# A change to a kernel

A Trainium2 kernel in Tile for eight cores. Each change is traced through the code before it is run; then its result is given, and at the end why.

## The inputs

From the reference program:

~~~python
D_MODEL = 1024
BATCH = 1
SEQ = 1024
DEPTH = 1
CTX_LEN = 256
GRID_W = 64
D_CONV = 1024
CONV_W = 3
N_HEADS = 8
DK = 64
DV = 128
D_MLSTM = N_HEADS * DV
D_FF = 4 * D_MODEL
CHUNK = 128
N_DIR = 2
N_BRANCH = 2
EPS = 1e-6
STATE_SPLITS = (N_HEADS * DK, D_MLSTM, N_DIR * N_HEADS, N_DIR * N_HEADS)
REST_SPLITS = (N_HEADS * DK, D_MLSTM, D_CONV, D_CONV, D_CONV, N_BRANCH * D_MODEL)
COL_SPLITS = STATE_SPLITS + REST_SPLITS
D_IN = sum(COL_SPLITS)
N_STATE_COLS = sum(STATE_SPLITS)
COL_OFFSETS = tuple(np.cumsum(COL_SPLITS)[:-1].tolist())
STATE_OFFSETS = tuple(np.cumsum(STATE_SPLITS)[:-1].tolist())
F_GATE_OFFSET = N_HEADS * DK + D_MLSTM + N_DIR * N_HEADS
kernel_name = "hybrid_conv_mlstm_prefix_dit"
_drawn_inputs = setup_float32
def setup_float32(seed: int = 0) -> dict:
    key = jax.random.key(0)
    ks = jax.random.split(key, 20)
    def nrm(k, shape, s):
        return jax.random.normal(k, shape, jnp.float32) * s
    b_in = nrm(ks[7], (DEPTH, D_IN), 0.02)
    b_in = b_in.at[:, F_GATE_OFFSET:F_GATE_OFFSET + N_DIR * N_HEADS].add(
        jnp.tile(jnp.linspace(3.0, 6.0, N_HEADS), N_DIR))
    return {
        "x": nrm(ks[0], (BATCH, SEQ, D_MODEL), 1.0),
        "c": nrm(ks[1], (BATCH, D_MODEL), 1.0),
        "ctx": nrm(ks[2], (BATCH, CTX_LEN, D_MODEL), 1.0),
        "c_ctx": nrm(ks[3], (D_MODEL,), 1.0),
        "w_mod": nrm(ks[4], (DEPTH, D_MODEL, 6 * D_MODEL), 0.5 * D_MODEL ** -0.5),
        "b_mod": nrm(ks[5], (DEPTH, 6 * D_MODEL), 0.02),
        "norm1_w": 1.0 + nrm(ks[6], (DEPTH, D_MODEL), 0.02),
        "w_in": nrm(ks[8], (DEPTH, D_MODEL, D_IN), D_MODEL ** -0.5),
        "b_in": b_in,
        "conv_w": nrm(ks[9], (DEPTH, CONV_W, D_CONV), 0.5),
        "mlstm_norm_w": 1.0 + nrm(ks[10], (DEPTH, D_MLSTM), 0.02),
        "w_conv_out": nrm(ks[11], (DEPTH, D_CONV, D_MODEL), D_CONV ** -0.5),
        "w_mlstm_out": nrm(ks[12], (DEPTH, D_MLSTM, D_MODEL), D_MLSTM ** -0.5),
        "w_out": nrm(ks[13], (DEPTH, D_MODEL, D_MODEL), D_MODEL ** -0.5),
        "norm2_w": 1.0 + nrm(ks[14], (DEPTH, D_MODEL), 0.02),
        "w_ff1": nrm(ks[15], (DEPTH, D_MODEL, D_FF), D_MODEL ** -0.5),
        "w_ff2": nrm(ks[16], (DEPTH, D_FF, D_MODEL), D_FF ** -0.5),
        "final_norm_w": 1.0 + nrm(ks[17], (D_MODEL,), 0.02),
    }
def setup_float32(seed=0):
    import zlib
    import numpy as np
    out = dict(_drawn_inputs(seed))
    spreads = {}
    factors = {'ctx': 24.792,
     'c_ctx': 27.344,
     'norm1_w': 6.798,
     'mlstm_norm_w': 64.0,
     'norm2_w': 48.784,
     'final_norm_w': 8.045,
     'w_mlstm_out': 3.082}
    for name, (base, spread) in spreads.items():
        noise = np.random.default_rng([zlib.crc32(name.encode()), seed]).standard_normal(out[name].shape)
        drawn = base * np.exp(spread * noise) if base else spread * noise
        out[name] = __import__('jax').numpy.asarray(drawn.astype(out[name].dtype))
    for name, factor in factors.items():
        out[name] = (out[name] * factor).astype(out[name].dtype)
    return out
def setup_inputs():
    return {k: jnp.asarray(v).astype(jnp.bfloat16) for k, v in setup_float32(0).items()}
~~~

## The kernel

This version passes the check below. Parts that the changes do not touch are left out, as marked.

~~~python
from contextlib import ExitStack
from concourse import bass, mybir
from concourse.libnrt import PhysicalAddress, get_dma_mask_from_physical, logical_to_physical_core_id
from concourse.kernels.custom_comms.mesh import tile_mesh_allgather_device, tile_mesh_alltoall_device
F32 = mybir.dt.float32
BF16 = mybir.dt.bfloat16
ACT = mybir.ActivationFunctionType
ALU = mybir.AluOpType
P = 128
T = 1024
D = 1024
KD = 8
EPS = 1e-6
BIG = -1.0e30
GROUPS = [list(range(8))]
# ... lines 16 to 24 left out
def kernel(tc, ins, outs):
# ... lines 26 to 30 left out
    pid = nc.partition_id()
    with ExitStack() as es:
# ... lines 33 to 37 left out
        cst = pool("cst")
        big = pool("big")
        wp = pool("wp", 5)
        rot = pool("rot", 2)
        sm = pool("sm", 2)
        dram = es.enter_context(tc.tile_pool(name="dram", bufs=1, space=bass.MemoryType.DRAM))
        ps_mm = es.enter_context(tc.psum_pool(name="ps_mm", bufs=4))
        ps_tr = es.enter_context(tc.psum_pool(name="ps_tr", bufs=2))
        ps_sm = es.enter_context(tc.psum_pool(name="ps_sm", bufs=2))
# ... lines 47 to 50 left out
        def smt(shape, dt=F32, name="sm"):
            return ps_sm.tile(shape, dt, name=name, tag="sm")
        cv = cst.tile([16, P], BF16, name="cv")
        wmod1 = big.tile([P, KD, 2, P], BF16, name="wmod1", tag="wmod1")
        wm_v = w_mod.rearrange("(k p) (s d) -> p k s d", p=P, d=D)
        for s in range(2):
            nc.sync.dma_start(out=wmod1[:, :, s, :], in_=wm_v[:, :, s, bass.ds(pid * P, P)])
        nc.scalar.dma_start(out=cv[0:8, :], in_=c.rearrange("o (k p) -> (o k) p", p=P))
        nc.scalar.dma_start(out=cv[8:16, :], in_=c_ctx.rearrange("(k p) -> k p", p=P))
        bi_v = b_in[:, 2080:8224].rearrange("o (s d) -> o s d", d=D)
# ... lines 61 to 63 left out
        nc.scalar.dma_start(out=br[:, 64:128], in_=b_in[:, bass.ds(pid * 64, 64)])
        nc.scalar.dma_start(out=br[:, 128:256], in_=b_in[:, bass.ds(pid * P + 512, P)])
        nc.scalar.dma_start(out=bg[:], in_=b_in[:, 1536:1568])
        nc.scalar.dma_start(out=br[:, 0:64], in_=b_in[:, bass.ds(pid * 64 + 1568, 64)])
        nc.scalar.dma_start(out=br[:, 260:388], in_=b_in[:, bass.ds(pid * P + 2080, P)])
        xst = big.tile([P, 10, D], BF16, name="xst", tag="xst")
# ... lines 70 to 72 left out
        wr0 = big.tile([P, KD, 388], BF16, name="wr0", tag="wr0")
        wg = big.tile([P, KD, 32], BF16, name="wg")
        wmrg = big.tile([P, KD, 2, P], BF16, name="wmrg", tag="wmrg")
        wcv = big.tile([P, KD, 3, P], BF16, name="wcv", tag="wcv")
        wi_v = w_in.rearrange("(k p) n -> p k n", p=P)
        w6 = w_in[:, 2080:8224].rearrange("(k p) (s d) -> p k s d", p=P, d=D)
        load_x(0)
        load_x(1)
        nc.sync.dma_start(out=wr0[:, :, 64:128], in_=wi_v[:, :, bass.ds(pid * 64, 64)])
# ... lines 82 to 89 stand in the diff
                 for hf in range(2) for kq in range(4)]
        wts = []
        slots = [wp.tile([P, KD, 512], BF16, name=f"ws{i}", tag=f"ws{i}", bufs=1)[:] for i in range(5)]
        def stream(n=1):
            for _ in range(n):
                if len(wts) < len(srcs):
                    t = slots[len(wts) % NSLOT]
                    nc.sync.dma_start(out=t, in_=srcs[len(wts)])
                    wts.append(t)
        identf = cst.tile([P, P], F32, name="identf")
        nc.gpsimd.memset(identf[:], 0.0)
        nc.gpsimd.affine_select(out=identf[:], in_=identf[:], compare_op=ALU.not_equal, fill=1.0, base=0,
                                pattern=[[-1, P]], channel_multiplier=1)
        identb = cst.tile([P, P], BF16, name="identb")
        nc.gpsimd.tensor_copy(out=identb[:], in_=identf[:])
        onesb = cst.tile([1, P], BF16, name="onesb")
        nc.gpsimd.memset(onesb[:], 1.0)
# ... lines 107 to 109 left out
        bm_v = b_mod.rearrange("o (s d) -> o s d", d=D)
        nc.gpsimd.dma_start(out=bm_row[:], in_=bm_v[:, 0:2, bass.ds(pid * P, P)])
        vec = cst.tile([23, P], BF16, name="vec")
        nc.gpsimd.dma_start(out=vec[0:8, :], in_=ins["norm1_w"][:, :].rearrange("o (k p) -> (o k) p", p=P))
        nc.gpsimd.dma_start(out=vec[8:16, :], in_=ins["norm2_w"][:, :].rearrange("o (k p) -> (o k) p", p=P))
        nc.gpsimd.dma_start(out=vec[16:19, :], in_=ins["conv_w"][0])
        nc.gpsimd.dma_start(out=vec[19:20, :], in_=ins["mlstm_norm_w"][:, :])
        nc.gpsimd.dma_start(out=vec[20:23, :], in_=bi_v[0, 1:4, bass.ds(pid * P, P)])
        def rsqrt(dst, ss, n, scale):
            t = sm.tile([P, n], F32, name="rs_t", tag="rs_t")
            nc.gpsimd.tensor_scalar(out=t[:], in0=ss, scalar1=scale, scalar2=EPS, op0=ALU.mult, op1=ALU.add)
            nc.gpsimd.tensor_tensor(out=dst, in0=t[:], in1=halfneg[:, 0:n], op=ALU.pow)
        ps_v = trt([P, 16], BF16, name="ps_v")
        nc.tensor.transpose(ps_v[:], cv[:], identb[0:16, 0:16])
# ... lines 124 to 128 left out
        nc.vector.tensor_scalar(out=hv[:], in0=ct[:], scalar1=0.5, scalar2=None, op0=ALU.mult)
        st = cst.tile([P, 2, KD], BF16, name="st")
# ... lines 131 to 136 left out
        m1_last = nc.tensor.matmul(ps_m1[:], lhsT=onesb[:, 0:2], rhs=bm_row[:].rearrange("o s d -> o (s d)"), start=False, stop=True)
# ... lines 138 to 140 left out
        tile_mesh_allgather_device(tc, m1r[:], m1s[:], "R a f -> S (R a) f", replica_groups=GROUPS)
        nc.gpsimd.dma_start(out=bmg[:], in_=bi_v[:, 4:6, bass.ds(pid * P, P)])
        bm2_row = cst.tile([1, 4, P], BF16, name="bm2_row")
        nc.gpsimd.dma_start(out=bm2_row[:], in_=bm_v[:, 2:6, bass.ds(pid * P, P)])
        gate_dma = nc.sync.dma_start(out=wg[:], in_=wi_v[:, :, 1536:1568])
        tc.add_manual_dep(gate_dma.ins, m1_last.ins.name, mybir.DependencyInfo(mybir.DependencyClass.Sync, mybir.DependencyReason.DATA))
        nc.sync.dma_start(out=wr0[:, :, 0:64], in_=wi_v[:, :, bass.ds(pid * 64 + 1568, 64)])
        load_x(2)
        load_x(3)
        nc.sync.dma_start(out=wr0[:, :, 260:388], in_=w6[:, :, 0, bass.ds(pid * P, P)])
        for i in range(4, 10):
            load_x(i)
        for s in range(3):
            nc.sync.dma_start(out=wcv[:, :, s, :], in_=w6[:, :, 1 + s, bass.ds(pid * P, P)])
        for s in range(2):
            nc.sync.dma_start(out=wmrg[:, :, s, :], in_=w6[:, :, 4 + s, bass.ds(pid * P, P)])
        wmod2 = big.tile([P, KD, 4, P], BF16, name="wmod2", tag="wmod2")
        for s in range(4):
            nc.sync.dma_start(out=wmod2[:, :, s, :], in_=wm_v[:, :, 2 + s, bass.ds(pid * P, P)])
        xo = big.tile([P, D], BF16, name="xo")
        nc.sync.dma_start(out=xo[:], in_=x[bass.ds(pid * P, P), :])
        fw = cst.tile([P, D], BF16, name="fw")
        nc.sync.dma_start(out=fw[:], in_=ins["final_norm_w"][:].rearrange("(o d) -> o d", o=1).to_broadcast([P, D]))
        stream(5)
        zsb = big.tile([P, 4096], BF16, name="zsb", tag="zsb")[:, 0:3840].rearrange("p (i b c) -> p i b c", i=10, b=2)
        qT = big.tile([P, 8, P], BF16, name="qT", tag="m2")
# ... lines 167 to 169 left out
                                pattern=[[1, P]], channel_multiplier=1)
        onesf = cst.tile([64, P], F32, name="onesf")
        nc.gpsimd.memset(onesf[:], 1.0)
        hsel = cst.tile([1, 2, P], F32, name="hsel")
        nc.gpsimd.memset(hsel[:], 0.0)
# ... lines 175 to 188 stand in the diff
        MR = cst.tile([1, 2, 2, 32], F32, name="MR")
        nc.gpsimd.memset(MR[:], 0.0)
# ... lines 191 to 199 stand in the diff
        def sumsq(i):
            junk = rot.tile([P, D], BF16, name="junk", tag="junk", bufs=1)
            nc.scalar.activation(junk[:], xst[:, i, :], ACT.Square, accum_out=ss[:, i:i + 1])
        def tok_T(i):
            tp = trt([P, KD, P], BF16, name="tp")
            for k in range(KD):
                nc.tensor.transpose(tp[:, k], xst[:, i, k * P:(k + 1) * P], identb[:])
            if i % 3 == 2:
                nc.scalar.copy(out=xT[:, :, i * P:(i + 1) * P], in_=tp[:])
            else:
                nc.vector.tensor_copy(out=xT[:, :, i * P:(i + 1) * P], in_=tp[:])
        for i in range(2):
            tok_T(i)
# ... lines 213 to 218 stand in the diff
        nc.vector.tensor_copy(out=vt[:], in_=ps_w[:])
        nc.vector.tensor_copy(out=wr0[:, :, 256:260],
                              in_=wg[:].rearrange("p k (g h) -> p k g h", h=8)[:, :, :, bass.ds(pid, 1)].rearrange("p k g h -> p k (g h)"))
        nc.vector.tensor_copy(out=br[:, 256:260],
                              in_=bg[:].rearrange("p (g h) -> p g h", h=8)[:, :, bass.ds(pid, 1)].rearrange("p g h -> p (g h)"))
        nc.vector.tensor_scalar(out=wr0[:, :, 64:128], in0=wr0[:, :, 64:128], scalar1=0.125, scalar2=None, op0=ALU.mult)
        nc.vector.tensor_scalar(out=br[:, 64:128], in0=br[:, 64:128], scalar1=0.125, scalar2=None, op0=ALU.mult)
        ps_mt = smt([P, 2, 16], name="ps_mt")
        for s in range(2):
            nc.tensor.matmul(ps_mt[:, s], lhsT=m1r[:, s * P:(s + 1) * P], rhs=identf[0:16, 0:16], start=True, stop=True)
# ... lines 229 to 231 left out
        for a in range(2):
            nc.vector.scalar_tensor_tensor(out=scl[:, a], in0=modc[:, 1, :, a], scalar=1.0, in1=vt[:, 0:8],
                                           op0=ALU.add, op1=ALU.mult)
# ... lines 235 to 239 left out
        for a, dst, go, lo in ((1, wc, 192, 64), (0, wx, 256, 0)):
            gf = sm.tile([P, KD, 4], F32, name="gf", tag="gf")
            nc.vector.tensor_mul(out=gf[:], in0=wr0[:, :, 256:260], in1=scl[:, a, :].unsqueeze(2).to_broadcast([P, KD, 4]))
            nc.vector.tensor_copy(out=dst[:, :, go:go + 4], in_=gf[:])
            nc.vector.tensor_sub(out=dst[:, :, go + 4:go + 8], in0=gf[:], in1=dst[:, :, go:go + 4])
            for k in range(KD):
                nc.vector.tensor_scalar(out=dst[:, k, 0:256 - lo], in0=wr0[:, k, lo:256], scalar1=scl[:, a, k:k + 1], scalar2=None, op0=ALU.mult)
        cb = []
        for a, lo, hi in ((1, 64, 260), (0, 0, 388)):
            pc = mmt([P, 388], name="pcb")
            for k in range(KD):
                nc.tensor.matmul(pc[:, lo:hi], lhsT=shb[:, 0, k, a:a + 1].to_broadcast([P, P]), rhs=wr0[:, k, lo:hi], start=(k == 0), stop=False)
            for k in range(KD):
                nc.tensor.matmul(pc[:, 256:260], lhsT=shb[:, 1, k, a:a + 1].to_broadcast([P, P]), rhs=wr0[:, k, 256:260], start=False, stop=False)
            nc.tensor.matmul(pc[:, lo:hi], lhsT=onesb[:], rhs=br[:, lo:hi], start=False, stop=True)
            t = cst.tile([P, hi - lo], F32, name=f"cb{a}")
            nc.scalar.copy(out=t[:], in_=pc[:, lo:hi])
            cb.insert(0, t)
        cbx, cbc = cb
        for k in range(KD):
            nc.vector.tensor_scalar(out=wx[:, k, 264:392], in0=wr0[:, k, 260:388], scalar1=scl[:, 0, k:k + 1], scalar2=None, op0=ALU.mult)
        graw = cst.tile([P, 10, 8], F32, name="graw")
        to1 = big.tile([P, 8, P], BF16, name="to1")
        def proj_in(i):
            psA = mmt([P, 392], name="psA")
            r = rstd[:, i:i + 1]
            if i < 2:
                for k in range(KD):
                    nc.tensor.matmul(psA[:, 64:264], lhsT=xT[:, k, i * P:(i + 1) * P], rhs=wc[:, k, :], start=(k == 0), stop=(k == 7))
                nc.vector.scalar_tensor_tensor(out=zsb[:, i, 0, 64:128], in0=psA[:, 64:128], scalar=r, in1=cbc[:, 0:64], op0=ALU.mult, op1=ALU.add)
                nc.vector.scalar_tensor_tensor(out=zsb[:, i, 1, 0:128], in0=psA[:, 128:256], scalar=r, in1=cbc[:, 64:192], op0=ALU.mult, op1=ALU.add)
                nc.vector.tensor_copy(out=graw[:, i, :], in_=psA[:, 256:264])
                return
            for k in range(KD):
                nc.tensor.matmul(psA[:], lhsT=xT[:, k, i * P:(i + 1) * P], rhs=wx[:, k, :], start=(k == 0), stop=(k == 7))
            nc.vector.tensor_copy(out=graw[:, i, :], in_=psA[:, 256:264])
            nc.vector.scalar_tensor_tensor(out=zsb[:, i, :, 0:128], in0=psA[:, 0:256].rearrange("p (b c) -> p b c", b=2), scalar=r,
                                           in1=cbx[:, 0:256].rearrange("p (b c) -> p b c", b=2), op0=ALU.mult, op1=ALU.add)
            tt = sm.tile([P, P], F32, name="tt", tag="tt")
            nc.vector.scalar_tensor_tensor(out=tt[:], in0=psA[:, 264:392], scalar=r, in1=cbx[:, 260:388], op0=ALU.mult, op1=ALU.add)
# ... lines 280 to 283 left out
        def qk_T(g):
            tq = trt([P, 2, 4, P], BF16, name="tq")
            for n in range(4):
                nc.tensor.transpose(tq[:, 0, n], zsb[:, 2 + 4 * g + n, 0, 0:128], identb[:])
            for n in range(4):
                nc.tensor.transpose(tq[:, 1, n], zsb[:, 2 + 4 * g + n, 0, 64:192], identb[:])
            nc.vector.tensor_copy(out=qT[0:64, 4 * g:4 * g + 4, :], in_=tq[0:64, 0])
            nc.scalar.copy(out=kqT[:, 4 * g:4 * g + 4, :], in_=tq[:, 1])
        for i in range(4, 7):
# ... lines 293 to 304 stand in the diff
        proj_in(4)
        tok_T(6)
        proj_in(5)
        tok_T(7)
        q_copy(0)
# ... lines 310 to 314 left out
        slots += [wl1[:, 0, :, 0:512], wl1[:, 1, :, 0:512]]
        stream(2)
        proj_in(8)
        qk_T(0)
        pcc = smt([P, 3], name="pcc")
        for s in range(3):
            for k in range(KD):
                nc.tensor.matmul(pcc[:, s:s + 1], lhsT=wcv[:, k, s, :], rhs=shb[:, 0, k, 0:1], start=(k == 0), stop=(k == 7))
        cc3 = cst.tile([P, 3], F32, name="cc3")
        nc.vector.tensor_add(out=cc3[:], in0=pcc[:], in1=vt[:, 20:23])
        for k in range(KD):
            nc.vector.tensor_scalar(out=wcv[:, k], in0=wcv[:, k], scalar1=scl[:, 0, k:k + 1], scalar2=None, op0=ALU.mult)
        snd_ag = big.tile([P, 8, 3, P], BF16, name="snd_ag")
        rcv_ag = big.tile([P, 8, 3, P], BF16, name="rcv_ag")
        rB = big.tile([P, 2, 512], F32, name="rB", tag="rB")
        conv_ps = {}
        def rstd_rows(hh):
            pr = mmt([P, 4, P], name="pr")
            for n in range(4):
                for v in range(2):
                    nc.tensor.matmul(pr[:, n], lhsT=rh[:, v, hh * 4 + n:hh * 4 + n + 1].to_broadcast([P, P]), rhs=identb[:],
                                     start=(v == 0), stop=(v == 1))
            nc.scalar.copy(out=rB[:, hh], in_=pr[:].rearrange("p n t -> p (n t)"))
        def conv_mm(hh, s):
            pc = mmt([P, 512], name="pc")
            for k in range(KD):
                nc.tensor.matmul(pc[:], lhsT=wcv[:, k, s, :], rhs=xT[:, k, 256 + hh * 512:256 + hh * 512 + 512], start=(k == 0), stop=(k == 7))
            t = rot.tile([P, 512], BF16, name="ct", tag=f"ct{s}")
            nc.vector.tensor_mul(out=t[:], in0=pc[:], in1=rB[:, hh])
            conv_ps[hh, s] = t
        def conv_fin(hh):
            gcs = rot.tile([P, 512], BF16, name="gcs", tag="gcs", bufs=1)
            nc.scalar.activation(gcs[:], conv_ps[hh, 1][:], ACT.Identity, bias=cc3[:, 1:2])
            u = rot.tile([P, 8, 64], BF16, name="u", tag="u", bufs=1)
            nc.vector.scalar_tensor_tensor(out=u[:].rearrange("p r w -> p (r w)"), in0=conv_ps[hh, 0][:], scalar=cc3[:, 0:1], in1=gcs[:],
                                           op0=ALU.add, op1=ALU.mult)
            a2 = rot.tile([P, 8, 64], F32, name="a2", tag="junk", bufs=1)
            nc.scalar.activation(a2[:], u[:], ACT.Copy, scale=vt[:, 17:18])
            nc.vector.scalar_tensor_tensor(out=a2[:, :, 1:64], in0=u[:, :, 0:63], scalar=vt[:, 16:17], in1=a2[:, :, 1:64], op0=ALU.mult, op1=ALU.add)
            nc.vector.scalar_tensor_tensor(out=a2[:, :, 0:63], in0=u[:, :, 1:64], scalar=vt[:, 18:19], in1=a2[:, :, 0:63], op0=ALU.mult, op1=ALU.add)
            gbs = rot.tile([P, 512], BF16, name="gbs", tag="gbs", bufs=1)
            nc.scalar.activation(gbs[:], conv_ps[hh, 2][:], ACT.Identity, bias=cc3[:, 2:3])
            nc.gpsimd.tensor_mul(out=snd_ag[:, hh * 4:(hh + 1) * 4, 0, :], in0=gbs[:].rearrange("p (s t) -> p s t", t=P),
                                 in1=a2[:].rearrange("p (s r) w -> p s (r w)", s=4))
        def merge_const():
            pm = mmt([P, 256], name="pm")
            for k in range(KD):
                nc.tensor.matmul(pm[:], lhsT=shb[:, 0, k, 0:1].to_broadcast([P, P]), rhs=wmrg[:, k].rearrange("p s d -> p (s d)"), start=(k == 0), stop=False)
            nc.tensor.matmul(pm[:], lhsT=onesb[:], rhs=bmg[:].rearrange("o s d -> o (s d)"), start=False, stop=True)
            t = cst.tile([P, 256], F32, name="cbm")
            nc.scalar.copy(out=t[:], in_=pm[:])
            for k in range(KD):
                nc.vector.tensor_scalar(out=wmrg[:, k], in0=wmrg[:, k], scalar1=scl[:, 0, k:k + 1], scalar2=None, op0=ALU.mult)
            return t
        def merge_mm(cc):
            pg = mmt([P, 256], name="pg")
            for k in range(KD):
                nc.tensor.matmul(pg[:], lhsT=xT[:, k, (cc + 2) * P:(cc + 3) * P], rhs=wmrg[:, k].rearrange("p s d -> p (s d)"),
                                 start=(k == 0), stop=(k == 7))
# ... lines 374 to 385 stand in the diff
        for lo, hi, cbt, off in ((0, 2, cbc, 192), (2, 10, cbx, 256)):
            nc.vector.tensor_add(out=G[:].rearrange("p g d i -> p (g d) i")[:, :, lo:hi], in0=gs[:].rearrange("p i g -> p g i")[:, :, lo:hi],
                                 in1=cbt[:, off:off + 4].unsqueeze(2).to_broadcast([P, 4, hi - lo]))
        nc.scalar.preload_act_table_set("natural_log_exp_and_others")
        fg = G[:, 1].rearrange("p d j -> p (d j)")
        af = cst.tile([P, 64], F32, name="af")
        nc.scalar.activation(af[:], fg, ACT.Abs)
        ef = cst.tile([P, 64], F32, name="ef")
        nc.scalar.activation(ef[:], af[:], ACT.Exp, scale=-1.0)
        lf1 = cst.tile([P, 64], F32, name="lf1")
# ... lines 396 to 411 stand in the diff
        nc.vector.tensor_copy(out=rows[32:64], in_=pgv[32:64, :, 1])
        abm = cst.tile([64, 3, P], F32, name="abm")
        cm = cst.tile([64, P], F32, name="cm")
# ... lines 415 to 429 stand in the diff
        nc.tensor.matmul(ps_c[:, 1], lhsT=abm[:, 1, 127:128], rhs=identf[0:64, 0:64], start=True, stop=True)
        crow = cst.tile([1, 2, 2, 10], F32, name="crow")
        pcr = ps_c[:].rearrange("o s (d j) -> o s d j", d=2)
        nc.vector.tensor_copy(out=crow[:, :, 0, :], in_=pcr[:, :, 0, 0:10])
        nc.vector.tensor_copy(out=crow[:, :, 1, 0:2], in_=pcr[:, :, 1, 0:2][:, :, ::-1])
        nc.vector.tensor_copy(out=crow[:, :, 1, 2:10], in_=pcr[:, :, 1, 2:10][:, :, ::-1])
        for d in range(2):
            nc.vector.tensor_tensor_scan(out=MP[:, 0, d, 1:11], data0=crow[:, 0, d], data1=crow[:, 1, d],
                                         initial=0.0, op0=ALU.max, op1=ALU.add)
# ... lines 439 to 444 left out
        conv_mm(0, 2)
        ps_b = smt([P, 139], name="ps_b")
# ... lines 447 to 455 left out
        nc.scalar.copy(out=mb[:], in_=ps_b[:, 0:138])
        mbv = mb[:, 0:128].rearrange("p (s d j) -> p s d j", s=2, d=2)
        conv_mm(1, 0)
        ps_k = smt([P, 3, 64], name="ps_k")
        for q in range(3):
            nc.tensor.matmul(ps_k[:, q], lhsT=abt[:, q], rhs=identf[0:64, 0:64], start=True, stop=True)
        cols = cst.tile([P, 3, 2, 32], F32, name="cols")
        nc.scalar.copy(out=cols[:].rearrange("p q d j -> p q (d j)"), in_=ps_k[:])
# ... lines 464 to 467 left out
        nc.vector.scalar_tensor_tensor(out=Ev[:, 2], in0=cols[:, 1, :, 0:10], scalar=-1.0, in1=cols[:, 2, :, 0:10], op0=ALU.mult, op1=ALU.subtract)
        nc.vector.tensor_scalar(out=Ev[:, 2], in0=Ev[:, 2], scalar1=88.0, scalar2=None, op0=ALU.min)
        nc.vector.tensor_copy(out=E[:, 60:70], in_=mb[:, 128:138])
        EX = cst.tile([P, 70], F32, name="EX")
        nc.scalar.activation(EX[:], E[:], ACT.Exp)
        EXv = EX[:, 0:60].rearrange("p (q d j) -> p q d j", q=3, d=2)
        Mr = cst.tile([64, 2, P], F32, name="Mr")
# ... lines 475 to 500 stand in the diff
                    nc.scalar.activation(Dt[:, cc, d], ps_d[:, n, d], ACT.Exp, bias=cols[:, 0, d, cc + 2:cc + 3])
        def smat(g):
            ps_s = smt([P, 4, P], name="ps_s")
            for n in range(4):
                nc.tensor.matmul(ps_s[:, n], lhsT=kqT[:, 4 * g + n, :], rhs=qT[:, 4 * g + n, :], start=True, stop=True)
            return ps_s
        def dpair(cp, ps_s):
# ... lines 508 to 513 stand in the diff
            for q in range(n):
                nc.tensor.matmul(ps_u[:, q], lhsT=kw[:, i0 + q].rearrange("p d k -> p (d k)"), rhs=zsb[:, i0 + q, 1, 0:129], start=True, stop=True)
            nc.scalar.copy(out=U[0:64, i0:i0 + n, :], in_=ps_u[0:64, 0:n])
            p1 = 0 if i0 == 0 else 12 - i0 - n
            nc.scalar.copy(out=U[64:128, p1:p1 + n, :][:, ::-1, :], in_=ps_u[64:128, 0:n])
        def states(lo, hi):
            for j in range(lo, hi):
                nc.vector.scalar_tensor_tensor(out=U[:, j], in0=U[:, j - 1], scalar=EX[:, 60 + j:61 + j], in1=U[:, j], op0=ALU.mult, op1=ALU.add)
# ... lines 522 to 561 stand in the diff
        hss = cst.tile([P, 8], F32, name="hss")
        hr = cst.tile([P, 8], F32, name="hr")
        y = big.tile([P, 8, P], BF16, name="y", tag="qs")
        def hout(cc):
            i = cc + 2
            ps_n = mmt([P, 2, 129], name="ps_n")
            nc.tensor.matmul(ps_n[:].rearrange("p d v -> p (d v)"), lhsT=qsT[:, cc], rhs=Cb[:, cc].rearrange("p d v -> p (d v)"),
                             start=True, stop=False)
            for d in range(2):
                nc.tensor.matmul(ps_n[:, d], lhsT=Dt[:, cc, d], rhs=zsb[:, i, 1, 0:129], start=False, stop=(d == 1))
            dn = sm.tile([P, 2], F32, name="dn", tag="dn")
            nc.vector.scalar_tensor_tensor(out=dn[:], in0=ps_n[:, :, 128], scalar=-1.0, in1=EXv[:, 2, :, i], op0=ALU.mult, op1=ALU.max)
# ... lines 574 to 576 left out
        def hout2(cc, ps_n, dn):
            hf = sm.tile([P, P], F32, name="hf", tag="hf")
            nc.scalar.mul(out=hf[:], in_=ps_n[:, 0, 0:128], mul=dn[:, 0:1])
            nc.vector.scalar_tensor_tensor(out=hA[:, cc], in0=ps_n[:, 1, 0:128], scalar=dn[:, 1:2], in1=hf[:], op0=ALU.mult, op1=ALU.add)
            hj = sm.tile([P, P], BF16, name="hj", tag="hj")
            nc.scalar.activation(hj[:], hA[:, cc], ACT.Square, accum_out=hss[:, cc:cc + 1])
        def hfin(g):
            sl = slice(4 * g, 4 * g + 4)
            ty = trt([P, 4, P], BF16, name="ty")
            for n in range(4):
                cc = 4 * g + n
                nc.vector.scalar_tensor_tensor(out=y[:, cc], in0=hA[:, cc], scalar=hr[:, cc:cc + 1], in1=to1[:, cc, :], op0=ALU.mult, op1=ALU.mult)
                nc.tensor.transpose(ty[:, n], y[:, cc], identb[:])
            nc.scalar.mul(out=snd_b[:, sl, :], in_=ty[:], mul=wnh[:])
        held = None
        for cc in range(8):
# ... lines 593 to 598 stand in the diff
        hout2(*held)
        rsqrt(hr[:, 4:8], hss[:, 4:8], 4, 1.0 / P)
# ... lines 601 to 606 stand in the diff
            pss = []
            for half in range(2):
                ps = mmt([P, 512], name=name)
                for k in range(KD):
                    nc.tensor.matmul(ps[:], lhsT=lhsT_of(k), rhs=wts[w0 + half][:, k, :], start=(k == 0), stop=(k == 7))
                pss.append(ps)
                stream()
                if after:
                    after(half, ps)
            return pss
        m = big.tile([P, D], BF16, name="m", tag="m2")
# ... lines 618 to 633 stand in the diff
                nc.tensor.transpose(tm[:, k], m[:, (hf * 4 + k) * P:(hf * 4 + k + 1) * P], identb[:])
            nc.scalar.activation(mT[:, hf * 4:hf * 4 + 4], tm[:], ACT.Copy, scale=0.5)
        x1 = big.tile([P, D], F32, name="x1", tag="wmod1")
        s4 = cst.tile([P, 4], F32, name="s4")
        def res1(hf, ps):
            sl = slice(hf * 512, hf * 512 + 512)
            nc.vector.tensor_mul(out=x1[:, sl], in0=ps[:], in1=g1[:].rearrange("p k d -> p (k d)")[:, sl])
            nc.vector.tensor_add(out=x1[:, sl], in0=x1[:, sl], in1=xo[:, sl])
            junk = rot.tile([P, D], BF16, name="junk", tag="junk", bufs=1)
            nc.scalar.activation(junk[:, 0:512], x1[:, sl], ACT.Square, accum_out=s4[:, hf:hf + 1])
        def row_rstd(c0, name):
# ... lines 645 to 647 left out
            rsqrt(r[:], sq[:], 1, 1.0 / D)
            return r
        proj(lambda k: mT[:, k, :], 4, "psO", res1)
        r2 = row_rstd(0, "r2")
        ps_2 = smt([P, 16], name="ps_2")
        nc.tensor.matmul(ps_2[:], lhsT=m2r[:], rhs=identf[0:16, 0:16], start=True, stop=True)
# ... lines 654 to 656 left out
        nc.vector.scalar_tensor_tensor(out=s2[:], in0=mod2[:, 8:16], scalar=1.0, in1=vt[:, 8:16], op0=ALU.add, op1=ALU.mult)
        xn2 = big.tile([P, D], BF16, name="xn2", tag="m2")
        nc.scalar.mul(out=xn2[:, 0:512], in_=x1[:, 0:512], mul=r2[:])
        nc.vector.tensor_scalar(out=xn2[:, 512:1024], in0=x1[:, 512:1024], scalar1=r2[:], scalar2=None, op0=ALU.mult)
        h2T = big.tile([P, KD, P], BF16, name="h2T", tag="T2")
        for hf in range(2):
            th2 = trt([P, 4, P], BF16, name="th2")
            for k in range(4):
                nc.tensor.transpose(th2[:, k], xn2[:, (hf * 4 + k) * P:(hf * 4 + k + 1) * P], identb[:])
            for k in range(4):
                kk = hf * 4 + k
                if k != 1:
                    nc.vector.tensor_scalar(out=h2T[:, kk], in0=th2[:, k], scalar1=s2[:, kk:kk + 1], scalar2=mod2[:, kk:kk + 1], op0=ALU.mult, op1=ALU.add)
                else:
                    nc.scalar.activation(h2T[:, kk], th2[:, k], ACT.Identity, scale=s2[:, kk:kk + 1], bias=mod2[:, kk:kk + 1])
        uT = big.tile([P, 32, P], BF16, name="uT", tag="wmod2")
        for nb in range(8):
# ... lines 674 to 677 left out
            stream()
# ... lines 679 to 681 left out
            nc.vector.scalar_tensor_tensor(out=uT[:, nb * 4:nb * 4 + 4, :].rearrange("p f t -> p (f t)"), in0=pff, scalar=0.0, in1=rl[:],
                                           op0=ALU.max, op1=ALU.mult)
        x2 = big.tile([P, D], F32, name="x2", tag="wmrg")
        fin = big.tile([P, D], BF16, name="fin", tag="m2")
        xw = big.tile([P, 1024], F32, name="xw", tag="rB")[:, 0:512]
        for hf in range(2):
            sl = slice(hf * 512, hf * 512 + 512)
            pz = mmt([P, 512], name="pz")
            for kq in range(4):
                for k in range(KD):
                    nc.tensor.matmul(pz[:], lhsT=uT[:, kq * 8 + k, :], rhs=wts[14 + hf * 4 + kq][:, k, :], start=(kq == 0 and k == 0),
                                     stop=(kq == 3 and k == 7))
                stream()
            nc.vector.tensor_mul(out=x2[:, sl], in0=pz[:], in1=g2.rearrange("p k d -> p (k d)")[:, sl])
            nc.vector.tensor_add(out=x2[:, sl], in0=x2[:, sl], in1=x1[:, sl])
            junk = rot.tile([P, D], BF16, name="junk", tag="junk", bufs=1)
            nc.scalar.activation(junk[:, 0:512], x2[:, sl], ACT.Square, accum_out=s4[:, 2 + hf:3 + hf])
            if hf == 0:
                nc.vector.tensor_mul(out=xw, in0=x2[:, sl], in1=fw[:, sl])
        r3 = row_rstd(2, "r3")
        nc.scalar.mul(out=fin[:, 0:512], in_=xw, mul=r3[:])
# ... lines 703 to 710 stand in the diff
                rank = arm.logical % 8
                if rank:
                    src = int(arm) % 128
# ... lines 714 to 723 stand in the diff
~~~

## The check

Each version is built for the chip and then run in the instruction-level simulator with its race detector on. The run must end, and the outputs must be finite and agree with the reference within bounds. A version can fail by a data race, a semaphore race, a deadlock, NaN or inf, wrong values, a read of memory that it has not written, or a refusal by the build. The simulator fills memory that was never written with NaN and refuses most reads of bytes that still belong to an earlier tile. Tile gives a tile its slot at its first write; tiles of one tag take their slots in the order in which the code first writes them, while other ready work may be reordered; a deadlock over slots is found when the kernel is built.

## Change 1, to the kernel above

~~~diff
--- before.py
+++ after.py
@@ -82,8 +82,8 @@
         nc.sync.dma_start(out=wr0[:, :, 128:256], in_=wi_v[:, :, bass.ds(pid * P + 512, P)])
         def kview(w, half):
             return w.rearrange("(k p) n -> p k n", p=P)[:, :, half * 512:(half + 1) * 512]
-        srcs = [kview(ins["w_conv_out"][0], hf) for hf in range(2)]
-        srcs += [kview(ins["w_mlstm_out"][0], hf) for hf in range(2)]
+        srcs = [kview(ins["w_mlstm_out"][0], hf) for hf in range(2)]
+        srcs += [kview(ins["w_conv_out"][0], hf) for hf in range(2)]
         srcs += [kview(ins["w_out"][0], hf) for hf in range(2)]
         srcs += [ins["w_ff1"][0].rearrange("(k p) n -> p k n", p=P)[:, :, nb * 512:(nb + 1) * 512] for nb in range(8)]
         srcs += [ins["w_ff2"][0][kq * 1024:(kq + 1) * 1024, hf * 512:(hf + 1) * 512].rearrange("(k p) n -> p k n", p=P)
@@ -175,14 +175,15 @@
         nc.gpsimd.memset(hsel[:, 0, 0:64], 1.0)
         nc.gpsimd.memset(hsel[:, 1, 64:128], 1.0)
         negib = cst.tile([P, 64], BF16, name="negib")
-        nc.gpsimd.tensor_scalar(out=negib[:], in0=identf[:, 0:64], scalar1=-1.0, scalar2=None, op0=ALU.mult)
+        nc.gpsimd.tensor_add(out=negib[:], in0=identf[:, 0:64], in1=identf[:, 64:128])
+        nc.gpsimd.tensor_scalar(out=negib[:], in0=negib[:], scalar1=-1.0, scalar2=None, op0=ALU.mult)
         mask = cst.tile([P, 2, P], BF16, name="mask")
         nc.gpsimd.memset(mask[:], 0.0)
         nc.gpsimd.affine_select(out=mask[:, 0], in_=mask[:, 0], compare_op=ALU.is_ge, fill=BIG, base=0,
                                 pattern=[[1, P]], channel_multiplier=-1)
         nc.gpsimd.affine_select(out=mask[:, 1], in_=mask[:, 1], compare_op=ALU.is_ge, fill=BIG, base=0,
                                 pattern=[[-1, P]], channel_multiplier=1)
-        Mb = cst.tile([P, 3, P], BF16, name="Mb")
+        Mb = cst.tile([P, 2, P], BF16, name="Mb")
         nc.gpsimd.memset(Mb[:], 0.0)
         G = cst.tile([P, 2, 2, 32], F32, name="G")
         nc.gpsimd.memset(G[:], 0.0)
@@ -191,9 +192,7 @@
         MP = cst.tile([1, 2, 2, 12], F32, name="MP")
         nc.gpsimd.memset(MP[:], 0.0)
         Cb = big.tile([P, 8, 2, 129], BF16, name="Cb")
-        nc.gpsimd.memset(Cb[:], 0.0)
         nc.gpsimd.memset(zsb[:, :, 1, 128:129], 1.0)
-        nc.gpsimd.memset(qT[64:128], 0.0)
         xT = big.tile([P, KD, 1280], BF16, name="xT", tag="xT")
         ss = cst.tile([P, 10], F32, name="ss")
         rstd = cst.tile([P, 10], F32, name="rstd")
@@ -213,6 +212,8 @@
         for i in range(4):
             sumsq(i)
         rsqrt(rstd[:, 0:4], ss[:, 0:4], 4, 1.0 / D)
+        nc.gpsimd.memset(qT[64:128], 0.0)
+        nc.gpsimd.memset(Cb[:], 0.0)
         ps_w = trt([P, 23], BF16, name="ps_w")
         nc.tensor.transpose(ps_w[:], vec[:], identb[0:23, 0:23])
         vt = cst.tile([P, 23], F32, name="vt")
@@ -293,12 +294,12 @@
             sumsq(i)
         proj_in(0)
         tok_T(2)
+        for i in range(7, 10):
+            sumsq(i)
+        rsqrt(rstd[:, 4:10], ss[:, 4:10], 6, 1.0 / D)
         proj_in(1)
         tok_T(3)
         proj_in(2)
-        for i in range(7, 10):
-            sumsq(i)
-        rsqrt(rstd[:, 4:10], ss[:, 4:10], 6, 1.0 / D)
         tok_T(4)
         proj_in(3)
         tok_T(5)
@@ -374,12 +375,14 @@
             t = sm.tile([P, 256], F32, name="mg", tag="mg")
             nc.vector.scalar_tensor_tensor(out=t[:], in0=pg[:], scalar=rstd[:, cc + 2:cc + 3], in1=cbm[:], op0=ALU.mult, op1=ALU.add)
             nc.scalar.activation(snd_ag[:, cc, 1:3].rearrange("p s d -> p (s d)"), t[:], ACT.Tanh, scale=0.5)
+        rh = cst.tile([P, 2, 8], BF16, name="rh")
+        nc.vector.tensor_copy(out=rh[:, 0], in_=rstd[:, 2:10])
+        nc.vector.tensor_sub(out=rh[:, 1], in0=rstd[:, 2:10], in1=rh[:, 0])
+        rstd_rows(0)
+        rstd_rows(1)
         cbm = merge_const()
         proj_in(9)
         q_copy(1)
-        rh = cst.tile([P, 2, 8], BF16, name="rh")
-        nc.vector.tensor_copy(out=rh[:, 0], in_=rstd[:, 2:10])
-        nc.vector.tensor_sub(out=rh[:, 1], in0=rstd[:, 2:10], in1=rh[:, 0])
         gs = cst.tile([P, 10, 4], F32, name="gs")
         nc.vector.tensor_add(out=gs[:], in0=graw[:, :, 0:4], in1=graw[:, :, 4:8])
         nc.vector.tensor_mul(out=gs[:], in0=gs[:], in1=rstd[:].unsqueeze(2).to_broadcast([P, 10, 4]))
@@ -396,16 +399,14 @@
         nc.scalar.activation(lf1[:], ef[:], ACT.Ln, bias=1.0)
         lf = cst.tile([P, 64], F32, name="lf")
         nc.vector.scalar_tensor_tensor(out=lf[:], in0=fg, scalar=0.0, in1=lf1[:], op0=ALU.min, op1=ALU.subtract)
-        rstd_rows(0)
-        rstd_rows(1)
         conv_mm(0, 0)
-        qk_T(1)
         ig = G[:, 0].rearrange("p d j -> p (d j)")
         ps_g = smt([64, 4, P], name="ps_g")
         nc.tensor.matmul(ps_g[:, 0], lhsT=ig, rhs=identf[:], start=True, stop=True)
         nc.tensor.matmul(ps_g[:, 1], lhsT=ig, rhs=antif[:], start=True, stop=True)
         nc.tensor.matmul(ps_g[:, 2], lhsT=lf[:], rhs=identf[:], start=True, stop=True)
         nc.tensor.matmul(ps_g[:, 3], lhsT=lf[:], rhs=antif[:], start=True, stop=True)
+        qk_T(1)
         rows = cst.tile([64, 2, P], F32, name="rows")
         pgv = ps_g[:].rearrange("p (q f) t -> p q f t", f=2)
         nc.vector.tensor_copy(out=rows[0:32], in_=pgv[0:32, :, 0])
@@ -415,15 +416,6 @@
         nc.vector.tensor_tensor_scan(out=abm[:, 1], data0=onesf[:], data1=rows[:, 1], initial=0.0, op0=ALU.mult, op1=ALU.add)
         nc.vector.tensor_sub(out=abm[:, 0], in0=rows[:, 0], in1=abm[:, 1])
         nc.vector.tensor_tensor_scan(out=cm[:], data0=abm[:, 0], data1=abm[:, 0], initial=BIG, op0=ALU.max, op1=ALU.max)
-        ps_m2 = smt([1, 512], name="ps_m2")
-        for k in range(KD):
-            nc.tensor.matmul(ps_m2[:], lhsT=st[:, 0, k:k + 1], rhs=wmod2[:, k].rearrange("p s d -> p (s d)"),
-                             start=(k == 0), stop=False)
-        nc.tensor.matmul(ps_m2[:], lhsT=onesb[:, 0:1], rhs=bm2_row[:].rearrange("o s d -> o (s d)"), start=False, stop=True)
-        m2s = cst.tile([1, 512], F32, name="m2s")
-        nc.vector.tensor_copy(out=m2s[:], in_=ps_m2[:])
-        m2d = dram.tile([8, 4, P], F32, name="m2d")
-        tile_mesh_allgather_device(tc, m2d[:].rearrange("r s p -> r (s p)"), m2s[:], "R a f -> S (R a) f", replica_groups=GROUPS)
         conv_mm(0, 1)
         ps_c = smt([1, 2, 64], name="ps_c")
         nc.tensor.matmul(ps_c[:, 0], lhsT=cm[:, 127:128], rhs=identf[0:64, 0:64], start=True, stop=True)
@@ -475,26 +467,24 @@
         nc.gpsimd.tensor_copy(out=Mb[0:64, 0], in_=abt[:, 2])
         nc.gpsimd.tensor_sub(out=Mr[:, 0], in0=abt[:, 2], in1=Mb[0:64, 0])
         nc.gpsimd.tensor_copy(out=Mb[0:64, 1], in_=Mr[:, 0])
-        nc.gpsimd.tensor_sub(out=Mb[0:64, 2], in0=Mr[:, 0], in1=Mb[0:64, 1])
+        nc.gpsimd.tensor_copy(out=Mb[64:128, 0], in_=Mb[0:64, 1])
+        nc.gpsimd.tensor_sub(out=Mb[0:64, 1], in0=Mr[:, 0], in1=Mb[0:64, 1])
         kw = big.tile([P, 1600], BF16, name="kw", tag="wc")[:, 0:1280].rearrange("p (i d k) -> p i d k", i=10, d=2)
         nc.vector.tensor_mul(out=kw, in0=zsb[:, :, 0, 64:128].unsqueeze(2).to_broadcast([P, 10, 2, 64]),
                              in1=EXv[:, 0].rearrange("p d j -> p j d").unsqueeze(3).to_broadcast([P, 10, 2, 64]))
         qs = big.tile([P, 8, 2, 64], BF16, name="qs", tag="qs")
         nc.gpsimd.tensor_mul(out=qs[:], in0=zsb[:, 2:10, 0, 0:64].unsqueeze(2).to_broadcast([P, 8, 2, 64]),
                              in1=EXv[:, 1, :, 2:10].rearrange("p d j -> p j d").unsqueeze(3).to_broadcast([P, 8, 2, 64]))
-        conv_mm(1, 1)
-        conv_fin(0)
-        conv_mm(1, 2)
         Dt = big.tile([P, 8, 2, P], BF16, name="Dt", tag="wmod1")
         def dmat(cp):
             ps_d = mmt([P, 2, 2, P], name="ps_d")
             for n in range(2):
                 cc = cp * 2 + n
+                nc.tensor.matmul(ps_d[:, n].rearrange("p d t -> p (d t)"), lhsT=identb[:], rhs=mask[:].rearrange("p d t -> p (d t)"), start=True, stop=False)
                 for d in range(2):
-                    nc.tensor.matmul(ps_d[:, n, d], lhsT=identb[:], rhs=mask[:, d, :], start=True, stop=False)
                     r = d * 32 + cc + 2
-                    for v in range(3):
-                        nc.tensor.matmul(ps_d[:, n, d], lhsT=negib[:, r:r + 1].to_broadcast([P, P]), rhs=Mb[:, v, :], start=False, stop=(v == 2))
+                    for v in range(2):
+                        nc.tensor.matmul(ps_d[:, n, d], lhsT=negib[:, r:r + 1].to_broadcast([P, P]), rhs=Mb[:, v, :], start=False, stop=(v == 1))
             for n in range(2):
                 cc = cp * 2 + n
                 for d in range(2):
@@ -508,6 +498,7 @@
             dmat(cp)
             nc.vector.tensor_mul(out=Dt[:, 2 * cp:2 * cp + 2], in0=Dt[:, 2 * cp:2 * cp + 2],
                                  in1=ps_s[:, 2 * (cp % 2):2 * (cp % 2) + 2].unsqueeze(2).to_broadcast([P, 2, 2, P]))
+        conv_mm(1, 1)
         U = big.tile([P, 1536], F32, name="U", tag="wcv")[:, 0:1290].rearrange("p (j v) -> p j v", v=129)
         for i0, n in ((0, 2), (2, 3), (5, 3), (8, 2)):
             ps_u = smt([P, 3, 129], name="ps_u")
@@ -522,40 +513,24 @@
         wnh = cst.tile([P, 1], F32, name="wnh")
         nc.gpsimd.tensor_scalar(out=wnh[:], in0=vt[:, 19:20], scalar1=0.5, scalar2=None, op0=ALU.mult)
         nc.gpsimd.tensor_scalar(out=to1[:], in0=to1[:], scalar1=1.0, scalar2=None, op0=ALU.add)
+        conv_mm(1, 2)
+        states(1, 9)
+        nc.gpsimd.tensor_copy(out=Cb[0:64, :, 0, :], in_=U[0:64, 1:9, :])
         ps_s0 = smat(0)
+        ps_s1 = smat(1)
+        dpair(0, ps_s0)
+        nc.scalar.copy(out=Cb[64:128, :, 1, :], in_=U[64:128, 1:9, :][:, ::-1, :])
         merge_mm(0)
-        dpair(0, ps_s0)
-        states(1, 3)
-        merge_mm(1)
         dpair(1, ps_s0)
-        states(3, 5)
-        merge_mm(2)
-        ps_s1 = smat(1)
-        dpair(2, ps_s1)
-        states(5, 7)
-        merge_mm(3)
-        dpair(3, ps_s1)
-        states(7, 9)
-        nc.gpsimd.tensor_copy(out=Cb[0:64, :, 0, :], in_=U[0:64, 1:9, :])
-        nc.scalar.copy(out=Cb[64:128, :, 1, :], in_=U[64:128, 1:9, :][:, ::-1, :])
         tqs = trt([P, 8, P], BF16, name="tqs")
         for cc in range(8):
             nc.tensor.transpose(tqs[:, cc], qs[:, cc].rearrange("p d k -> p (d k)"), identb[:])
         qsT = big.tile([P, 8, P], BF16, name="qsT")
         nc.vector.tensor_copy(out=qsT[:], in_=tqs[:])
-        merge_mm(4)
-        conv_fin(1)
-        for cc in range(5, 8):
-            merge_mm(cc)
-        tile_mesh_alltoall_device(tc, rcv_ag[:].rearrange("p r s d -> p r (s d)"), snd_ag[:].rearrange("p r s d -> p r (s d)"), replica_groups=GROUPS)
-        g1 = big.tile([P, KD, P], F32, name="g1", tag="wmrg")
-        nc.sync.dma_start(out=g1[:], in_=m2d[:, 0, :].unsqueeze(0).to_broadcast([P, KD, P]))
-        m2r = cst.tile([16, P], F32, name="m2r")
-        nc.sync.dma_start(out=m2r[0:8, :], in_=m2d[:, 1, :])
-        nc.sync.dma_start(out=m2r[8:16, :], in_=m2d[:, 2, :])
-        wl2 = big.tile([P, 2, KD, 640], BF16, name="wl2", tag="xT")
-        slots += [wl2[:, 0, :, 0:512], wl2[:, 1, :, 0:512]]
-        stream(2)
+        merge_mm(1)
+        dpair(2, ps_s1)
+        merge_mm(2)
+        dpair(3, ps_s1)
         snd_b = big.tile([P, 8, P], BF16, name="snd_b")
         rcv_b = big.tile([P, 8, P], BF16, name="rcv_b")
         hA = big.tile([P, 8, P], F32, name="hA", tag="rB")
@@ -593,6 +568,8 @@
             got = (cc,) + hout(cc)
             if held:
                 hout2(*held)
+            if cc in (1, 3, 5):
+                merge_mm(3 + cc // 2)
             if cc == 4:
                 rsqrt(hr[:, 0:4], hss[:, 0:4], 4, 1.0 / P)
             held = got
@@ -601,6 +578,28 @@
         hfin(0)
         hfin(1)
         tile_mesh_alltoall_device(tc, rcv_b[:], snd_b[:], replica_groups=GROUPS)
+        merge_mm(6)
+        conv_fin(0)
+        merge_mm(7)
+        conv_fin(1)
+        tile_mesh_alltoall_device(tc, rcv_ag[:].rearrange("p r s d -> p r (s d)"), snd_ag[:].rearrange("p r s d -> p r (s d)"), replica_groups=GROUPS)
+        wl2 = big.tile([P, 2, KD, 640], BF16, name="wl2", tag="xT")
+        slots += [wl2[:, 0, :, 0:512], wl2[:, 1, :, 0:512]]
+        stream(2)
+        ps_m2 = smt([1, 512], name="ps_m2")
+        for k in range(KD):
+            nc.tensor.matmul(ps_m2[:], lhsT=st[:, 0, k:k + 1], rhs=wmod2[:, k].rearrange("p s d -> p (s d)"),
+                             start=(k == 0), stop=False)
+        nc.tensor.matmul(ps_m2[:], lhsT=onesb[:, 0:1], rhs=bm2_row[:].rearrange("o s d -> o (s d)"), start=False, stop=True)
+        m2s = cst.tile([1, 512], F32, name="m2s")
+        nc.vector.tensor_copy(out=m2s[:], in_=ps_m2[:])
+        m2d = dram.tile([8, 4, P], F32, name="m2d")
+        tile_mesh_allgather_device(tc, m2d[:].rearrange("r s p -> r (s p)"), m2s[:], "R a f -> S (R a) f", replica_groups=GROUPS)
+        g1 = big.tile([P, KD, P], F32, name="g1", tag="wmrg")
+        nc.sync.dma_start(out=g1[:], in_=m2d[:, 0, :].unsqueeze(0).to_broadcast([P, KD, P]))
+        m2r = cst.tile([16, P], F32, name="m2r")
+        nc.sync.dma_start(out=m2r[0:8, :], in_=m2d[:, 1, :])
+        nc.sync.dma_start(out=m2r[8:16, :], in_=m2d[:, 2, :])
         g2 = big.tile([P, 2 * KD, P], F32, name="g2", tag="zsb")[:, 0:KD]
         nc.sync.dma_start(out=g2, in_=m2d[:, 3, :].unsqueeze(0).to_broadcast([P, KD, P]))
         def proj(lhsT_of, w0, name, after=None):
@@ -618,16 +617,16 @@
         ma = big.tile([P, 12, P], F32, name="ma", tag="wcv")[:, 0:8]
         mbt = big.tile([P, 1552], F32, name="mbt", tag="wr0")[:, 0:1024].rearrange("p (r d) -> p r d", d=P)
         mT = big.tile([P, KD, P], BF16, name="mT", tag="T2")
+        def gate_b(hf, ps):
+            nc.vector.scalar_tensor_tensor(out=mbt[:, hf * 4:hf * 4 + 4, :], in0=rcv_ag[:, hf * 4:hf * 4 + 4, 2, :], scalar=1.0,
+                                           in1=ps[:].rearrange("p (r d) -> p r d", d=P), op0=ALU.add, op1=ALU.mult)
         def gate_a(hf, ps):
             nc.vector.scalar_tensor_tensor(out=ma[:, hf * 4:hf * 4 + 4, :], in0=rcv_ag[:, hf * 4:hf * 4 + 4, 1, :], scalar=1.0,
                                            in1=ps[:].rearrange("p (r d) -> p r d", d=P), op0=ALU.add, op1=ALU.mult)
-        def gate_b(hf, ps):
-            nc.vector.scalar_tensor_tensor(out=mbt[:, hf * 4:hf * 4 + 4, :], in0=rcv_ag[:, hf * 4:hf * 4 + 4, 2, :], scalar=1.0,
-                                           in1=ps[:].rearrange("p (r d) -> p r d", d=P), op0=ALU.add, op1=ALU.mult)
             nc.vector.tensor_add(out=m[:, hf * 512:(hf + 1) * 512], in0=ma[:, hf * 4:hf * 4 + 4, :].rearrange("p r d -> p (r d)"),
                                  in1=mbt[:, hf * 4:hf * 4 + 4, :].rearrange("p r d -> p (r d)"))
-        proj(lambda k: rcv_ag[:, k, 0, :], 0, "psY", gate_a)
-        proj(lambda k: rcv_b[:, k, :], 2, "psY", gate_b)
+        proj(lambda k: rcv_b[:, k, :], 0, "psY", gate_b)
+        proj(lambda k: rcv_ag[:, k, 0, :], 2, "psY", gate_a)
         for hf in range(2):
             tm = trt([P, 4, P], BF16, name="tm")
             for k in range(4):
@@ -703,8 +702,7 @@
         nc.vector.scalar_tensor_tensor(out=fin[:, 512:1024], in0=x2[:, 512:1024], scalar=r3[:], in1=fw[:, 512:1024], op0=ALU.mult, op1=ALU.mult)
         every = big.tile([P, 10, D], BF16, name="every", tag="xT")[:, 0:8]
         out_v = out[0].rearrange("(r p) d -> p r d", p=P)
-        with tc.collective(replica_groups=GROUPS, shared_outs=[every], sems=1) as cc:
-            (recv,) = cc.sems
+        with tc.collective(replica_groups=GROUPS, shared_outs=[every], sems=2) as cc:
             phys = [logical_to_physical_core_id(lg, 0, trn_type="TRN2") for lg in range(8)]
             n_in = sum(bin(get_dma_mask_from_physical(p, phys[0])).count("1") for p in phys[1:])
             for arm in tc.SwitchCoreId([ET.Pool], n=512):
@@ -714,10 +712,13 @@
                     dst = logical_to_physical_core_id(arm.logical - rank, arm.node_id_4, trn_type="TRN2")
                     pa = PhysicalAddress.from_phys(dst, node_id=arm.node_id_4)
                     mask = get_dma_mask_from_physical(src, dst)
-                    cc.remote_dma(every[:, rank, :], fin[:], remote_sem=recv, pid=pa.pnc, routing_id=pa.rid, dma_engine_mask=mask)
+                    for n in range(2):
+                        cc.remote_dma(every[n * 64:n * 64 + 64, rank, :], fin[n * 64:n * 64 + 64, :], remote_sem=cc.sems[n], pid=pa.pnc, routing_id=pa.rid, dma_engine_mask=mask)
                 else:
                     cc.wait_entry_barrier(synchronizes=[every])
-                    cc.wait_inc(recv, n_in, acquire=[every])
+                    for n in range(2):
+                        cc.wait_inc(cc.sems[n], n_in, acquire=[every[n * 64:n * 64 + 64]])
         with tc.If(pid == 0):
-            nc.sync.dma_start(out=out_v[:, 1:8], in_=every[:, 1:8])
             nc.scalar.dma_start(out=out_v[:, 0], in_=fin[:])
+            for n in range(2):
+                nc.sync.dma_start(out=out_v[n * 64:n * 64 + 64, 1:8], in_=every[n * 64:n * 64 + 64, 1:8])
~~~

### Trace

1. The diff in order.
 - `srcs`: the mlstm and conv weight pairs trade places (stream indices 0-3).
 - `negib` gains a second identity block; `Mb` goes from 3 to 2 planes; the memsets of `Cb` and `qT[64:128]` move later.
 - sumsq 7-9 and the rsqrt of `rstd[:, 4:10]` move ahead of `proj_in(1)`.
 - `rh` and `rstd_rows` move ahead of `merge_const`; `qk_T(1)` moves behind the `ps_g` matmuls.
 - `ps_m2`, `m2d` and their allgather move to the tail; `Mb` is packed over 128 partitions.
 - `dmat`: one mask matmul per `n`, two planes. `conv_mm(1, 1)`, `conv_mm(1, 2)` and `conv_fin` move, tag `wcv` being concerned.
 - Order of states, smat, dpair and merge; merges inside the hout loop; order of collectives; `wl2`, `g1` and `m2r` later.
 - `gate_b` before `gate_a`; the final gather in two halves with two semaphores.

2. Weights. `stream` fills `wts` in `srcs` order, so `wts[0:2]` is mlstm and `wts[2:4]` is conv. The calls are `proj(lambda k: rcv_b[:, k, :], 0, ...)` and `proj(lambda k: rcv_ag[:, k, 0, :], 2, ...)`, which match; `w_out` stays at 4. `gate_b` writes `mbt` for hf 0 and 1, then `gate_a` writes `ma[hf]` and adds the `mbt` half already written. Paired correctly.

3. Does the packed `Mb` still add three parts? `negib[p, r]` is -1 at p = r and p = r+64, from `identf[:, 0:64]` plus `identf[:, 64:128]`. The operands differ only in free offset, and 0 and ±1 are exact in bf16. `Mb[0:64, 0]` = hi, `Mb[0:64, 1]` = mid, `Mb[64:128, 0]` = mid copied, then `Mb[0:64, 1]` = Mr - mid. For r = 2 (cc 0, d 0): plane 0 gives -(hi + mid), plane 1 gives -(lo + 0). For r = 41 (cc 7, d 1) the rows are 41 and 105. `Mb[64:128, 1]` is read as zero, and the whole-tile memset `nc.gpsimd.memset(Mb[:], 0.0)` stays and writes it.

4. The copy from partitions 0-63 to 64-127 is on GpSimd, with both sides in SBUF and 64 partitions from an aligned start. The Trainium skill's GPSIMD page warns that a Pool instruction reading partitions another core wrote just before needs a semaphore wait. The read bytes `Mb[0:64, 1]` are a tracked tile access, so the RAW edge is generated, and so is the WAR edge to the in-place subtract. An operand whose output starts at another partition is not forbidden by the skill; some builder risk remains.

5. `dmat` flags. `ps_d` is 2*2*128*4 = 2048 bytes, one bank. For n = 0 one start matmul writes columns 0-255, then four matmuls without start add to columns 0-127 and 128-255, whose bits are set. For n = 1 the start clears the whole bank's bits, as the skill's PSUM page says, but not the data; n = 0 is already complete and receives no more adds. Columns 256-511 then follow the same course. By the bits, the sums are kept.

6. Tag `wcv`: does `conv_mm(1, 2)` read `wcv` after `U` took its bytes? `U = big.tile(..., tag="wcv")` stands before it, and `nc.scalar.copy(out=U[0:64, i0:i0 + n, :], ...)` is written in the code ahead of `conv_mm(1, 2)`. The slot is granted at the first write, and the release of `wcv` depends on all accessors, including the late matmuls. So the first `U` copy is held until those eight matmuls finish; the bytes are not overwritten.

7. Does that hold close a cycle? `U` copy 0 waits on `conv_mm(1, 2)`. Its matmuls need `xT`, `wcv` and a `ps_mm` slot behind `conv_mm(1, 1)`, whose evacuation multiplies by `rB`, ready long before. Tag `ct2` has two slots, for (0, 2) and (1, 2). `ps_u` trips 0 and 1 fill the two `sm` slots and trip 2 waits on the `U` copies, but `conv_mm` takes no `sm` slot and no `U` operand. PE work that is ready may go ahead of the blocked third `ps_u` matmul. No edge returns to `U`, so the wait ends.

8. Other slots. `ct0`, `ct1` and `ct2` each hold hh 0 and 1 until `conv_fin`: two tiles, two slots. `ps_s0` and `ps_s1` occupy both `sm` slots; dmat, merge and hout use `mm`, tqs uses the transpose pool, and `ps_m2` comes after `dpair(3)`. In the hout loop, two `ps_n` and one `pg` fit four `mm` buffers. `rB` is last read by `conv_mm(1, 2)`, traced before the first `hA` write. `a2` and `junk` are both 2048 bytes.

9. Merge coverage: 0, 1, 2 before the loop; cc 1, 3, 5 give 3, 4, 5; then 6 and 7. `conv_fin(0)` and `conv_fin(1)` fill plane 0, all before the exchange of `snd_ag`. `xT` is last read by `merge_mm(7)`, ahead of `wl2`; `wmrg` likewise ahead of `g1`. `wmod2` is now read by `ps_m2`, still ahead of `uT`. `m2d` is written by the allgather before `g1`, `m2r` and `g2` read it. All cores run one program, so the collective order agrees.

10. Moved inputs. `qT[64:128]` is still zeroed ahead of `smat`, and `Cb` ahead of its two half copies. `rstd[:, 4:10]` has sumsq 4-6 from the loop above and 7-9 just before it. `rh` precedes both `rstd_rows` calls and `rB` precedes every `conv_mm`. `states(1, 9)` covers j 1 to 8 in order, and both `Cb` copies follow.

11. Final gather. Each sender of rank 1-7 issues n = 0 to `every[0:64]` with `sems[0]` and n = 1 to `every[64:128]` with `sems[1]`, under the same mask. Each semaphore collects the popcounts of seven masks, which is `n_in`. The receiver waits on each separately and acquires that half, so no increment of one can meet the other wait. `out_v[:, 1:8]` is written in the same halves, and column 0 comes from `fin`. The two waits cover all 128 partitions.

12. Weighing: the riskiest new access is `conv_mm(1, 2)` reading `wcv` after `U` is written in the code. The release over all accessors closes it, and step 7 finds no cycle. Smaller doubts are the partition-shifting Pool copy and the half-height remote DMAs, neither of which shows a fault. The forecast is a pass.

Verdict before the run: it passes the check (chance of passing: 82 in 100).

### Result

The version deadlocked.

~~~text
concourse.bass_interp.DeadlockException: Deadlock detected!
Tile wl2_1275 (needed by I-1276, InstDMACopy from kernel.py::97) is waiting for a slot of tag 'xT' of pool 'big' (bufs=1); all of that tag's slots are held by xT_273.
Tile U_877 (needed by I-881, InstTensorCopy from kernel.py::507) is waiting for a slot of tag 'wcv' of pool 'big' (bufs=1); all of that tag's slots are held by wcv_147.
Tile ps_u_889 (needed by I-890, InstMatmult from kernel.py::506) is waiting for a slot of tag 'sm' of pool 'ps_sm' (bufs=2); all of that tag's slots are held by ps_u_878, ps_u_883.
If the tiles on a line above must be live at the same time, raise bufs= for their tag or give some of them another tag.
Core 0, ins I-882, InstTensorCopy from kernel.py::509 deadlocked waiting for instruction I-881, InstTensorCopy from kernel.py::507 to start in instruction I-882
Core 0, ins I-887, InstTensorCopy from kernel.py::507 deadlocked waiting for instruction I-882, InstTensorCopy from kernel.py::509 to start in instruction I-887
Core 0, ins I-888, InstTensorCopy from kernel.py::509 deadlocked waiting for instruction I-887, InstTensorCopy from kernel.py::507 to start in instruction I-888
Core 0, ins I-891, InstMatmult from kernel.py::506 deadlocked waiting for instruction I-890, InstMatmult from kernel.py::506 to start in instruction I-891
Core 0, ins I-892, InstMatmult from kernel.py::506 deadlocked waiting for instruction I-890, InstMatmult from kernel.py::506 to start in instruction I-892
Core 0, ins I-893, InstTensorCopy from kernel.py::507 deadlocked waiting for instruction I-890, InstMatmult from kernel.py::506 to complete in instruction I-893
Core 0, ins I-893, InstTensorCopy from kernel.py::507 deadlocked waiting for instruction I-892, InstMatmult from kernel.py::506 to complete in instruction I-893
Core 0, ins I-893, InstTensorCopy from kernel.py::507 deadlocked waiting for instruction I-888, InstTensorCopy from /op
~~~

## Why change 1 failed

Another version passed the same check. Against the failing version:

~~~diff
--- before.py
+++ after.py
@@ -484,7 +484,7 @@
                 for d in range(2):
                     r = d * 32 + cc + 2
                     for v in range(2):
-                        nc.tensor.matmul(ps_d[:, n, d], lhsT=negib[:, r:r + 1].to_broadcast([P, P]), rhs=Mb[:, v, :], start=False, stop=(v == 1))
+                        nc.tensor.matmul(ps_d[:, n, d], lhsT=negib[:, r:r + 1].to_broadcast([P, P]), rhs=Mb[:, v, :], start=False, stop=(d == 1 and v == 1))
             for n in range(2):
                 cc = cp * 2 + n
                 for d in range(2):
@@ -499,7 +499,7 @@
             nc.vector.tensor_mul(out=Dt[:, 2 * cp:2 * cp + 2], in0=Dt[:, 2 * cp:2 * cp + 2],
                                  in1=ps_s[:, 2 * (cp % 2):2 * (cp % 2) + 2].unsqueeze(2).to_broadcast([P, 2, 2, P]))
         conv_mm(1, 1)
-        U = big.tile([P, 1536], F32, name="U", tag="wcv")[:, 0:1290].rearrange("p (j v) -> p j v", v=129)
+        U = big.tile([P, 1552], F32, name="U", tag="wr0")[:, 0:1290].rearrange("p (j v) -> p j v", v=129)
         for i0, n in ((0, 2), (2, 3), (5, 3), (8, 2)):
             ps_u = smt([P, 3, 129], name="ps_u")
             for q in range(n):
~~~

The failure is a deadlock over slots, built around `U = big.tile([P, 1536], F32, name="U", tag="wcv")`. The change moved `conv_mm(1, 2)` below the U copies, yet it still reads `wcv` in `lhsT=wcv[:, k, s, :]`. The message shows `wcv_147` holding the only slot (bufs=1) while `U_877` waits for it at I-881, the first `nc.scalar.copy(out=U[0:64, ...` . `wcv` is released only after all its accessors, and eight of them are written after that copy.

The copies I-882, I-887 and I-888 wait in a chain behind I-881, so `ps_u_878` and `ps_u_883` are never drained. They hold both `sm` slots, and `ps_u_889` (I-890) waits. Likely the matmuls of `conv_mm(1, 2)` stand behind I-890 on TensorE in Tile's order, which closes the ring; the printed part does not name that pair. `wl2_1275` waits only as a consequence, since later merges and `conv_mm(1, 2)` read `xT`.

The repair gives `U` the tag `wr0`, whose reads all stand before U's first write. U needs 1290*4 = 5160 of the 6208 bytes, and `mbt` follows later. This removes the edge itself, and the version passes. The other line that differs changes only the `stop` flag of a `dmat` matmul; it gives no tile another tag and moves no instruction, so it has no part in this deadlock. In the kernel before the change `U` also had `wcv`, but all six `conv_mm` calls stood above it.

On a chip. The build stops while the instructions are being ordered, so no program exists and nothing reaches a chip.

The trace in hindsight. Step 6 found the real edge: the first `U` copy is held until the eight matmuls of `conv_mm(1, 2)` finish. Step 7 then dismissed it with "PE work that is ready may go ahead of the blocked third `ps_u` matmul". That is false in this kernel: one of the lines left out enters `tc.manual_schedule(engines={ET.PE, ET.DVE, ET.Activation, ET.Pool, ET.SP})`, so TensorE issues in the order written. Its conclusion, "No edge returns to `U`", and step 12's "step 7 finds no cycle" are false for the same reason. The same step had already counted that two `ps_u` tiles fill `sm` and that the third waits on the `U` copies, so every part of the ring but the last was on the page.

The order of the code would have shown the danger: `for i0, n in ((0, 2), (2, 3), (5, 3), (8, 2))` makes four tiles for two slots, and the late reader of `wcv` stands after all of them. Under `tc.manual_schedule`, in a one-slot tag, a reader of the old tile written after the new tile's first write deadlocks the build if its engine is listed in `engines=` and it stands there behind that write or behind work that waits for it.

Step 11 also misstates `cc.wait_inc`: it only declares the counts, and the later reads of the two halves of `every` wait for them.

To carry over. Under `tc.manual_schedule`, when a change moves a read of a tile below the first write of another tile that takes its slot in a one-buffer tag, treat it as a deadlock if the read's engine is listed in `engines=` and the read stands there behind that write or behind work that waits for it; there is no reordering past a blocked instruction on a listed engine to close it.
